# A change to a kernel

A Trainium2 kernel in raw Bass. Each change is traced through the code before it is run; then its result is given, and at the end why.

## The inputs

From the reference program:

~~~python
D_MODEL = 1024
BATCH = 1
SEQ = 512
DEPTH = 1
D_MIX = D_MODEL
D_A = D_MIX // 2
D_B = D_MIX - D_A
HEAD_A = 64
G_A = D_A // HEAD_A
HEAD_B = 64
H_B = D_B // HEAD_B
CHUNK = 128
DECAY_RANK = 64
ICLR_RANK = 64
LN_EPS = 1e-5
GN_EPS = 64e-5
ALPHA = (2 * DEPTH) ** 0.25
BETA = (8 * DEPTH) ** -0.25
N_COLS_A = 3 * D_A
N_COLS_B = 4 * D_B + DECAY_RANK + ICLR_RANK
N_COLS = N_COLS_A + N_COLS_B
DEPTH_2 = 2
N_MIXERS = 2
N_MLA = (DEPTH_2 + 1) // 2
N_HGRN = DEPTH_2 // 2
MLA_HEADS = 8
MLA_Q_LORA = 512
MLA_KV_LORA = 256
MLA_NOPE = 128
MLA_ROPE = 64
MLA_V = 128
ROPE_BASE = 10000.0
ATTN_BLOCK = 128
HGRN_HEADS = 8
HGRN_DK = D_MODEL // HGRN_HEADS
HGRN_DV = D_MODEL // HGRN_HEADS
HGRN_CHUNK = 32
D_FF = 4 * D_MODEL
EPS = 1e-6
_drawn_inputs = setup_inputs
def setup_inputs(seed=0):
    out = dict(first_inputs(seed))
    for name, value in second_inputs(seed + 1).items():
        if name != "x":
            out[name + "_2"] = value
    return out
def setup_inputs(seed=0):
    import zlib
    import numpy as np
    out = dict(_drawn_inputs(seed))
    spreads = {}
    factors = {'ln_v_g': 7.281,
     'ln_v_b': 28.845,
     'gn_g': 4.516,
     'gn_b': 3.895,
     'hgrn_lb_logits_2': 8.0,
     'b_spatial': 3.641}
    for name, (base, spread) in spreads.items():
        noise = np.random.default_rng([zlib.crc32(name.encode()), seed]).standard_normal(out[name].shape)
        drawn = base * np.exp(spread * noise) if base else spread * noise
        out[name] = __import__('jax').numpy.asarray(drawn.astype(out[name].dtype))
    for name, factor in factors.items():
        out[name] = (out[name] * factor).astype(out[name].dtype)
    return out
~~~

## The kernel

This version passes the check below. Parts that the changes do not touch are left out, as marked.

~~~python
from contextlib import ExitStack
import numpy as np
import concourse.bass as bass
from concourse import mybir
F32 = mybir.dt.float32
F32R = mybir.dt.float32r
I32 = mybir.dt.int32
ALU = mybir.AluOpType
ACT = mybir.ActivationFunctionType
AX = mybir.AxisListType.X
P = 128
def block_kernel(nc, x, c, w_ada, b_ada, w_in, mu_b, ln_v_g, ln_v_b, w_spatial, b_spatial, w0, w_up, a0, a_up,
# ... lines 13 to 15 left out
    T, D = x.shape[1], x.shape[2]
    KT = D // P
    TT = T // P
# ... lines 19 to 25 left out
    NQ = FF // D
    HEADS = 8
    NOPE, ROPE = 128, 64
    QL = mla_q_norm.shape[1] // P
    KVL = mla_kv_norm.shape[1] // P
# ... lines 31 to 37 left out
    with ctx:
# ... lines 39 to 41 left out
        def at(name, kb, shape, dt=F32):
            placed[name] = nc.alloc_sbuf_tensor_at(name, shape, dt, offset=base + int(kb * 1024))
            return placed[name]
        def sem(name):
            return ctx.enter_context(nc.semaphore(name))
        WR = at("w_raw", 0, [P, 2, 8, P])
        WH = at("w_high", 8, [P, 2, 8, P], F32R)
        WL = at("w_low", 16, [P, 2, 8, P], F32R)
        XH = at("resid", 24, [P, KT, T])
        AH = at("act_high", 40, [P, KT, T], F32R)
        AL = at("act_low", 56, [P, KT, T], F32R)
        M = at("mix_out", 72, [P, KT, T])
        HH = at("hid_high", 88, [P, KT, T], F32R)
        HL = at("hid_low", 104, [P, KT, T], F32R)
        TMP = [at(f"tmp{n}", 120 + 2 * n, [P, T]) for n in range(6)]
        R1 = at("rstd_a", 132, [P, T])
        R2 = at("rstd_b", 134, [P, T])
# ... lines 59 to 63 left out
        MOD = at("mod", 140.25, [P, 24])
        SMALL = at("small", 140.375, [P, 96])
        CST = at("consts", 140.75, [P, 8])
# ... lines 67 to 103 left out
        S = at("state", 113.25, [P, JA, CH])
# ... lines 105 to 126 left out
        CQ = at("latents", 141, [P, QL + KVL, T])
        CQH = at("latents_high", 153, [P, QL + KVL, T], F32R)
        CQL = at("latents_low", 165, [P, QL + KVL, T], F32R)
        R3 = at("rstd_kv", 187, [P, T])
# ... lines 131 to 136 left out
        PRB = [at(f"probs{n}", (187, 189, 149, 151)[n], [P, T]) for n in range(TT)]
        PT = at("probs_t", 191, [P, 2, TT, P])
        COS = at("cos", 195, [P, T])
        SIN = at("sin", 197, [P, T])
        ANG = at("angle", 199, [P, T])
        ANGK = at("angle_k", 201, [P, T], I32)
        PIX = at("positions_sb", 141, [P, T], I32)
        CMASK = at("causal_mask", 203, [P, P])
        QG = at("hg_q", 141, [P, T])
        FG = at("hg_f", 143, [P, T])
        KG = at("hg_k", 145, [P, T])
        BG = at("hg_b", 147, [P, T])
# ... lines 149 to 174 left out
        LNSQ = at("ln_squares", 88, [P, KT, T])
        BON = at("bonus", 120, [P, JA, T])
        SQP = at("sq_prep", 120, [P, JA, T])
        FC = at("inv_freq_sb", 205, [P, 1])
# ... lines 179 to 184 left out
        PB = [ctx.enter_context(nc.psum_tensor(f"bank{n}", [P, 512], F32)) for n in range(8)]
# ... lines 186 to 219 left out
        V0 = N0 + 5 * HEADS // 2
        F0 = V0 + KT
        G0 = F0 + 2 * KT * NQ
        W0 = G0 + 4 * HEADS
        E0 = W0 + KT
        NJ = E0 + 2 * KT * NQ
        USE = {"in": 0, "out": 1, "mla": 2, "mla_o": 3, 0: 4, 1: 6, "hgrn_o": 8, 2: 9}
        HALF = [slice(0, T // 2), slice(T // 2, T)]
        HALF_T = TT // 2
# ... lines 229 to 234 stand in the diff
            if c == c0 + KT - 1:
                return WHZ, WLZ
            if c == c0 + KT:
                return WHY, WLY
            s = (c + 1) % 2 if c in (c0 + KT + 1, c0 + KT + 2) else c % 2
            return WH[:, s], WL[:, s]
# ... lines 241 to 246 left out
        pos_loaded = sem("pos_loaded")
        ada_loaded = [sem("ada_loaded0"), sem("ada_loaded1")]
        w_loaded = [sem("w_loaded0"), sem("w_loaded1")]
        w_hi, w_lo = sem("w_hi"), sem("w_lo")
        job_done = sem("job_done")
        act_hi, act_lo = sem("act_hi"), sem("act_lo")
# ... lines 253 to 257 left out
        free = {n: sem("free_" + n) for n in ("a", "b", "o", "mi", "h", "mo", "f0", "g", "go", "f1")}
# ... lines 259 to 279 left out
        ln_pe, ln_dve, ln_act = sem("ln_pe"), sem("ln_dve"), sem("ln_act")
        nm_dve, nm_pe, nm_act, nm_sq = sem("nm_dve"), sem("nm_pe"), sem("nm_act"), sem("nm_sq")
        rp_ang, rp_sin = sem("rp_ang"), sem("rp_sin")
# ... lines 283 to 290 left out
        nm_dev, pre_sq, gained = sem("nm_dev"), sem("pre_sq"), sem("gained")
        f_up, f_dn = [sem("free_up0"), sem("free_up1")], [sem("free_dn0"), sem("free_dn1")]
        g_vt, g_vc = sem("g_vt"), sem("g_vc")
        g_sig, g_gate, g_f, g_ln, g_diff, g_exp, g_ops, g_sc, g_at, g_kt, g_inc, g_st, g_out, g_sq, g_ss, g_sd, g_fin = (
            sem("g_" + n) for n in ("sig", "gate", "f", "ln", "diff", "exp", "ops", "sc", "at", "kt", "inc", "st", "out",
# ... lines 296 to 310 left out
        def loads(c):
            return c // 2 + 1 + sum(1 for d in DOUBLE if d <= c and d % 2 == c % 2)
# ... lines 313 to 317 left out
        def add_tile_squares(engine, use, src=M):
# ... lines 319 to 325 left out
        GLN, BLN = MOD[:, 0:KT], MOD[:, KT:2 * KT]
        LAT_BANK = (PB[1], PB[0], PB[4], PB[5], PB[1], PB[0])
        LAT = [QL + k for k in range(KVL)] + list(range(QL))
        RQ, RQS, RQN = (SMALL[:, 32 + TT * n:32 + TT * (n + 1)] for n in range(3))
# ... lines 330 to 354 left out
        def _(sp):
# ... lines 356 to 424 left out
        def _(gp):
# ... lines 426 to 466 left out
                             pattern=[[0, NH], [-1, P]], channel_multiplier=1).then_inc(wsp_masked, 1)
            def low(c0, r=0, kt=8, m=P):
                gp.wait_ge(w_hi, c0 + 1 + r)
# ... lines 470 to 476 stand in the diff
                        .then_inc(act_lo, 1)
            def low_x(c, c0):
                wh, wl = weights(c, c0)
                gp.wait_ge(w_hi, c + 1)
                gp.tensor_tensor(wl[:, :, :], WR[:, c % 2, :, :], wh[:, :, :].bitcast(F32), ALU.subtract)\
                    .then_inc(w_lo, 1)
            def low_half(b, h):
                for k in range(KT):
                    n = (2 * b + h) * KT + k + 1
                    gp.wait_ge(gained, n + KT)
                    gp.wait_ge(act_hi, (USE[b] + h) * KT + k + 1)
                    gp.tensor_tensor(AL[:, k, HALF[h]], M[:, k, HALF[h]], AH[:, k, HALF[h]].bitcast(F32),
                                     ALU.subtract).then_inc(act_lo, 1)
# ... lines 490 to 556 left out
            low(H0 - 1, m=ROPE)
            for g in range(VGRP):
                low(H0 + g)
            low(rope_job(0), kt=QL)
            for n in range(HEADS):
                low(nope_job(n), kt=QL)
                if n and n % 2 == 0:
# ... lines 564 to 576 stand in the diff
            gp.memset(TG[0][:, :], 1.0)
            gp.memset(HRST[:, :], 1.0)
            gp.memset(AT[:, :, :], 0.0)
            low(F0 + 5)
# ... lines 581 to 596 left out
            with gp.Fori(2, HEADS * 2) as i:
                for s in range(2):
                    low(G0 + s, i * 2)
            low_mixer_out(W0)
            boundary(2, W0)
            low_mlp(E0)
            low_x(NJ - 2, NJ - KT)
# ... lines 604 to 628 stand in the diff
                pe.wait_ge(const_ready, 1)
                for signal, n in waits:
                    pe.wait_ge(signal, n)
# ... lines 632 to 655 left out
            def part(c, bank_credit, use, k0, k1, hi=AH, lo=AL):
                if k0 == 0:
                    pe.wait_ge(w_lo, c + 1)
                    pe.wait_ge(*bank_credit)
                for k in range(k0, k1):
                    pe.wait_ge(act_lo, KT * USE[use] + k + 1)
                    for w, a in ((WH, hi), (WH, lo), (WL, hi)):
                        mm = pe.matmul(PB[c % 2][:, :], w[:, c % 2, k, :], a[:, k, :],
                                       start=(k == 0 and w is WH and a is hi), stop=(k == KT - 1 and w is WL))
                if k1 == KT:
                    mm.then_inc(job_done, 1)
# ... lines 667 to 852 left out
            def half_job(c, c0, bank, h, hi, lo, passes, hooks=None, k0=0, k1=KT, first=None, last=None):
                wh, wl = weights(c, c0)
# ... lines 855 to 898 left out
            def head(b, c0, fr, f0, n_act):
                c1 = c0 + KT
                def ready(signal, h):
# ... lines 902 to 921 left out
            def after_head(c0, fr, f0, hook=None):
                c = c0 + KT + 3
                wh, wl = weights(c, c0)
# ... lines 925 to 947 left out
            norms = [0]
# ... lines 949 to 982 left out
            def step(n, o):
# ... lines 984 to 1005 left out
                def nope(k0, k1):
                    c = nope_job(n)
                    if k0 == 0:
                        pe.wait_ge(w_lo, c + 1)
# ... lines 1010 to 1016 left out
                    if k1 == QL:
                        mm.then_inc(job_done, 1)
# ... lines 1019 to 1062 left out
                if n is None:
                    part(V0 + 1, (free["mo"], 2), "mla_o", 2, 4)
                if o is not None:
                    values(3)
            mla_pipeline(step)
            part(V0 + 1, (free["mo"], 2), "mla_o", 4, KT - 1)
            part(V0, (free["mo"], 1), "mla_o", KT - 1, KT)
# ... lines 1070 to 1076 stand in the diff
            tail(0, V0, free["mo"], 0, squares_at(0), AH, AL)
            head(0, V0, free["mo"], 0, squares_at(0))
            def mlp(l, j0, c_before, fr_before, f0_before):
                def up(q, i0):
                    with pe.Fori(i0, KT // 2) as i:
                        for s in range(2):
                            job(j0 + s, q * 2 * KT + i * 2, f_up[l], q * KT + i * 2 + s + 1)
                def down(q, last=False):
                    hold((f_up[l], q * KT + KT + 1))
                    for s in range(2):
                        job(j0 + KT + s, q * 2 * KT, f_dn[l], q * KT + s + 1, hi=HH, lo=HL,
                            ready=(m_hidlo, q * KT + l * NQ * KT) if s == 0 else None)
# ... lines 1089 to 1102 left out
                pe.wait_ge(nm_dve, norms[0])
# ... lines 1104 to 1106 left out
                mm.then_inc(nm_pe, 1)
# ... lines 1108 to 1117 left out
            def hgrn(n, o, second=False):
                if second:
                    pe.wait_ge(w_lo, G0 + 5)
# ... lines 1121 to 1124 left out
                    mm.then_inc(job_done, 1)
# ... lines 1126 to 1188 left out
                mm.then_inc(g_vt, 1)
            hgrn(0, None)
            hgrn(1, 0, second=True)
# ... lines 1192 to 1199 stand in the diff
            mlp(1, E0, W0, free["go"], 0)
            tail(3, NJ - KT, f_dn[1], LAST_DN, squares_at(3), HH, HL)
            def turn_out(h, k0, k1):
                for k in range(k0, k1):
# ... lines 1204 to 1220 left out
        def _(act):
# ... lines 1222 to 1225 left out
            def high(c0, r=0, kt=8, m=P):
                act.wait_ge(w_loaded[c0 % 2], loads(c0) * 16 + r * 8)
                if c0 >= 2:
                    act.wait_ge(job_done, c0 - 1 + r)
                act.activation(WH[:, c0 % 2, 0:kt, 0:m], WR[:, c0 % 2, 0:kt, 0:m], ACT.Copy).then_inc(w_hi, 1)
            for k in range(KT):
                act.wait_ge(x_turned, k + 1)
                act.activation(XH[:, k, :], PB[k % 6][:, :], ACT.Copy).then_inc(x_read, 1)
# ... lines 1234 to 1238 left out
            for k in range(KT):
                act.activation(AH[:, k, :], XH[:, k, :], ACT.Identity, scale=MOD[:, KT + k:KT + k + 1],
                               bias=MOD[:, k:k + 1]).then_inc(act_hi, 1)
            for i in range(3 * JA):
                if i:
                    high(A0 + i + 1)
                act.wait_ge(job_done, A0 + i + 1)
# ... lines 1246 to 1267 left out
            def shifted(n):
                high(B0 + n + 1)
                act.wait_ge(job_done, B0 + n + 1)
# ... lines 1271 to 1305 left out
            def step(k1, s1, k2, s2, k3, s3):
                if k1 is not None:
# ... lines 1308 to 1318 left out
                    act.activation(X1T[:, :, :].rearrange(flat), PB[2][:, 0:JA * CH], ACT.Copy).then_inc(pw_act, 1)
# ... lines 1320 to 1326 left out
                if k1 is not None:
                    act.wait_ge(mv_done, k1 + 1)
                    act.activation(ZS[s1][:, :, :].rearrange(flat), PB[0][:, 0:JA * CH], ACT.Copy).then_inc(mv_read, 1)
                if k1 is not None:
                    act.wait_ge(pw_pe, k1 * 4 + 2)
                    act.activation(X1T[:, :, :].rearrange(flat), PB[2][:, 0:JA * CH], ACT.Copy).then_inc(pw_act, 1)
                if k2 is not None:
                    act.wait_ge(in_pe, k2 * 4 + 3)
                    act.activation(F2[:, :, :].rearrange(flat), PB[5][:, 0:JA * CH], ACT.Copy).then_inc(in_act, 1)
# ... lines 1336 to 1340 left out
                if k1 is not None:
                    act.wait_ge(pw_pe, k1 * 4 + 3)
                    act.activation(X1T[:, :, :].rearrange(flat), PB[2][:, 0:JA * CH], ACT.Copy).then_inc(pw_act, 1)
# ... lines 1344 to 1352 left out
            for k in range(KT):
# ... lines 1354 to 1356 left out
                act.activation(AH[:, k, :], src, ACT.Copy).then_inc(act_hi, 1)
            act.wait_ge(act_lo, 8 * (USE["out"] + 1))
            act.dma_start(PIX[:, :], positions[0].partition_broadcast(P)).then_inc(pos_loaded, 16)
            for h in range(2):
                act.dma_start(FC[h * ROPE:(h + 1) * ROPE, :], inv_freq).then_inc(pos_loaded, 16)
            def square_centred(k):
# ... lines 1363 to 1366 left out
                act.activation(LNSQ[:, k, :], M[:, k, :], ACT.Square).then_inc(ln_sq, 1)
            for k in range(2, 6):
                high(O0 + k)
            for k in range(3):
                square_centred(k)
# ... lines 1372 to 1379 stand in the diff
            high(I0)
# ... lines 1381 to 1386 stand in the diff
            act.activation(PB[5][:, :], R2[:, :], ACT.Exp, scale=-0.5).then_inc(ln_act, 1)
            norms, squares = [0], [0]
            def squares_of(src, n, ready, first):
                for k in range(n):
                    squares[0] += 1
                    if ready is not None:
                        act.wait_ge(ready, first + k)
                    act.wait_ge(nm_sq, squares[0])
                    act.activation(TMP[(squares[0] - 1) % 2][:, :], src[:, k, :], ACT.Square).then_inc(nm_act, 1)
            def rstd_of(n, dst, bank, eps=3):
                norms[0] += 1
                act.wait_ge(nm_pe, norms[0])
                act.activation(dst[:, :], PB[bank][:, :], ACT.Ln, scale=1.0 / n, bias=CST[:, eps:eps + 1])
                act.drain()
                act.activation(dst[:, :], dst[:, :], ACT.Exp, scale=-0.5).then_inc(nm_dev, 1)
            def pre_norm_of_mla():
                for k in range(KT):
# ... lines 1404 to 1418 stand in the diff
            def square_latent(j):
                squares_of(CQ[:, LAT[j]:LAT[j] + 1, :], 1, free["mi"], 3 + j)
            square_latent(0)
            high(I0 + 3)
# ... lines 1423 to 1429 stand in the diff
                act.wait_ge(cq_hi, k + 1)
                latent_high(QL + k)
# ... lines 1432 to 1442 stand in the diff
            def values_copied(g):
                for t in range(TT):
                    if t < TT - 1:
                        act.wait_ge(g_vt, g * (TT - 1) + t + 1)
                    else:
                        act.wait_ge(job_done, H0 + g + 1)
                    act.activation(VALL[:, t, g * 4 * P:(g + 1) * 4 * P], PB[4 + t][:, :], ACT.Copy).then_inc(g_vc, 1)
            values_copied(0)
# ... lines 1451 to 1459 stand in the diff
                    act.wait_ge(h_mx, o * TT + q + 1)
                    act.activation(PRB[q][:, 0:w], PB[SBANK[q]][:, 0:w], ACT.Exp, scale=RQS[:, q:q + 1],
                                   bias=SMALL[:, 8 + q:9 + q], accum_out=SMALL[:, 16 + q:17 + q])
                    act.drain()
                    act.sem_inc(h_exp, 1)
                def turned(q):
                    act.wait_ge(h_pt, o * TT + q + 1)
                    act.activation(PT[:, q % 2, 0:q + 1, :].rearrange("p b s -> p (b s)"),
                                   PB[4 + q % 2][:, 0:(q + 1) * P], ACT.Copy).then_inc(h_ptr, 1)
# ... lines 1469 to 1476 left out
                else:
                    high(key_job(n), kt=KVL)
                if o is not None:
                    exponentials(0)
                    exponentials(1)
                    exponentials(2)
# ... lines 1483 to 1488 stand in the diff
                    act.activation(QN[n % 2][:, :], PB[c % 2][:, :], ACT.Copy).then_inc(h_q, 1)
                if even and n:
                    high(key_job(n), kt=KVL)
# ... lines 1492 to 1495 left out
                if n is not None:
                    if n + 1 < HEADS:
                        high(nope_job(n + 1), kt=QL)
                    else:
                        high(V0)
                    c = key_job(n)
                    act.wait_ge(job_done, c + 1)
# ... lines 1503 to 1508 stand in the diff
                        .then_inc(act_hi, 1)
            mla_pipeline(step)
            def high_x(c, c0, done=None):
                act.wait_ge(w_loaded[c % 2], loads(c) * 16)
                if done is not None:
                    act.wait_ge(job_done, done)
                act.activation(weights(c, c0)[0][:, :, :], WR[:, c % 2, :, :], ACT.Copy).then_inc(w_hi, 1)
            outs = [0]
            def square_out(k, cols, bank=None):
# ... lines 1518 to 1520 left out
                act.wait_ge(nm_sq, squares[0] + (0 if bank is None else 1))
                dst = TMP[(squares[0] - 1) % 2] if bank is None else bank
                act.activation(dst[:, cols], M[:, k, cols], ACT.Square).then_inc(nm_act, 1)
            def boundary(b, c0, gains, scaled=False, prefetched=True):
                whole = slice(0, T)
                last = gains is None
                def dev(h):
# ... lines 1528 to 1531 left out
                    else:
                        for t in range(h * HALF_T, (h + 1) * HALF_T):
                            act.activation(DEVC[:, t:t + 1], PB[2][:, t:t + 1], ACT.Sqrt, scale=PRES[:, t:t + 1],
                                           bias=CST[:, 3:4])
                    act.drain()
                    act.sem_inc(hf_dev, 1)
                def spread(h, k0, k1):
                    if last:
                        return
                    for k in range(k0, k1):
                        act.wait_ge(resid_ready, (2 * b + h + 1) * KT + k + 1)
                        act.activation(M[:, k, HALF[h]], XH[:, k, HALF[h]], ACT.Copy, scale=gain(*gains, k))\
                            .then_inc(gained, 1)
                        act.activation(AH[:, k, HALF[h]], XH[:, k, HALF[h]], ACT.Copy, scale=gain(*gains, k))\
                            .then_inc(act_hi, 1)
# ... lines 1547 to 1553 stand in the diff
                        high_x(c0 + KT - 2, c0)
                    square_out(k, whole)
                high_x(c0 + KT - 1, c0)
                square_out(WHOLE, HALF[0], PB[5])
# ... lines 1558 to 1578 left out
                for k in range(KT):
                    act.wait_ge(act_lo, (USE[b] + 1) * KT + k + 1)
                    act.activation(M[:, k, :], XH[:, k, :], ACT.Square).then_inc(pre_sq, 1)
            boundary(0, V0, (0, 2))
            def mlp(l, j0):
# ... lines 1584 to 1598 left out
                def hidden(q, i, s, bank=None):
                    act.wait_ge(job_done, j0 + 1 + s + q * 2 * KT + i * 2)
# ... lines 1601 to 1615 left out
                if l == 0:
                    act.wait_ge(lb_diff, 1)
                    act.activation(LBS[:, HEADS:3 * HEADS], LBS[:, HEADS:3 * HEADS], ACT.Exp).then_inc(lb_exp, 1)
                with act.Fori(1, NQ - 1) as q:
                    up(q)
                    down(q)
                up(NQ - 1)
# ... lines 1623 to 1629 stand in the diff
                else:
                    act.wait_ge(g_sc, o + 1)
                    act.activation(KDT[:, :, :].rearrange("p t d -> p (t d)"), PB[3][:, :], ACT.Copy)\
                        .then_inc(g_kt, 1)
                if n is not None:
# ... lines 1635 to 1639 left out
                    act.activation(TG[2][:, :], FG[:, :], ACT.Ln).then_inc(g_ln, 1)
# ... lines 1641 to 1644 left out
                if o is not None:
                    act.wait_ge(g_out, o + 1)
                    if not second:
                        act.wait_ge(act_lo, 8 * USE["hgrn_o"] + o)
# ... lines 1649 to 1652 left out
                if n is not None:
                    act.wait_ge(g_diff, n + 1)
                    act.activation(QREL[:, :], LREL[:, :], ACT.Exp)
                    act.activation(KREL[:, :], LREL[:, :], ACT.Exp, scale=-1.0)
                    act.activation(KDEC[:, :], TG[0][:, :], ACT.Exp)
                    act.activation(QDEC[:, :], BG[:, :], ACT.Exp)
                    act.activation(EBL[:, :], BG[:, :].rearrange("p (c t) -> p c t", t=HC)[:, :, HC - 1], ACT.Exp)
                    act.drain()
# ... lines 1661 to 1666 stand in the diff
                    act.drain()
# ... lines 1668 to 1673 stand in the diff
                        .then_inc(g_vc, 1)
                    if o is not None:
                        high(G0 + 5, n * 4)
                if o is not None:
                    act.wait_ge(g_fin, o + 1)
                    act.activation(HH[:, bass.ds(o, 1), :], OG[:, :].rearrange("p (a t) -> p a t", a=1), ACT.Copy)\
                        .then_inc(act_hi, 1)
            hgrn(0, None)
            hgrn(1, 0, second=True)
# ... lines 1683 to 1688 stand in the diff
                for a in range(2):
                    act.wait_ge(out_t, 2 * h + a + 1)
                    for t in range(HALF_T if h == 0 else 1):
                        act.activation(OTOK[:, HALF_T * h + t, a * T:(a + 1) * T], OUTB[2 * a + t][:, :], ACT.Copy)\
                            .then_inc(out_h if a == 0 else out_r, 1)
        @block.vector
        def _(dve):
# ... lines 1696 to 1699 left out
            def tt(out_, a, b, op):
                return dve.tensor_tensor(out_, a, b, op)
            def stt(out_, a, sc, b, op0, op1):
                return dve.scalar_tensor_tensor(out=out_, in0=a, scalar=sc, in1=b, op0=op0, op1=op1)
            def after(signal, n=1):
                dve.drain()
                dve.sem_inc(signal, n)
            MUL, ADD, SUB = ALU.mult, ALU.add, ALU.subtract
# ... lines 1708 to 1734 left out
            for k in range(KT):
# ... lines 1736 to 1738 left out
                dve.wait_ge(act_hi, k + 1)
                tt(AL[:, k, :], t[:, :], AH[:, k, :].bitcast(F32), SUB).then_inc(act_lo, 1)
# ... lines 1741 to 1928 left out
            dve.wait_ge(job_done, O0)
# ... lines 1930 to 1943 left out
            def low_out(k):
                src = U[:, k, :] if k < JA else CS[:, k - JA, :]
                dve.wait_ge(act_hi, 8 * USE["out"] + k + 1)
                tt(AL[:, k, :], src, AH[:, k, :].bitcast(F32), SUB).then_inc(act_lo, 1)
# ... lines 1948 to 1965 left out
            def out_tile(k):
                dve.wait_ge(job_done, O0 + k + 1)
# ... lines 1968 to 1985 left out
            dve.wait_ge(ln_pe, 1)
# ... lines 1987 to 1989 left out
            out_tile(3)
            for k in range(3):
# ... lines 1992 to 2015 stand in the diff
                add_square(k)
            out_tile(5)
# ... lines 2018 to 2026 left out
            out_tile(7)
            dve.sem_inc(free["mi"], 2)
# ... lines 2029 to 2050 stand in the diff
            def rstd_ready():
                devs[0] += 1
                dve.wait_ge(nm_dev, devs[0])
            outs = [0]
            def boundary(b, c0, fr, layer, which, adding=False):
                whole = slice(0, T)
                inner = HALF_T * P
                def evict(k, cols, bank):
# ... lines 2059 to 2064 left out
                    dve.sem_inc(fr, 1)
                    dve.sem_inc(mx_out, 1)
                def add_square(cols, first=False, bank=None):
# ... lines 2068 to 2070 left out
                    if first:
                        dve.tensor_copy(SQA[:, cols], t[:, cols]).then_inc(nm_sq, 1)
                    else:
                        tt(SQA[:, cols], t[:, cols], SQA[:, cols], ADD).then_inc(nm_sq, 1)
                    dve.drain()
                def rstd(h):
# ... lines 2077 to 2079 left out
                    dve.sem_inc(nm_sq, 1)
# ... lines 2081 to 2089 left out
                def residual(h, k0, k1):
                    for k in range(k0, k1 + 1):
                        if k < k1:
                            tt(PB[4][:, HALF[k % 2]], M[:, k, HALF[h]], PB[3][:, HALF[h]], MUL)
                        if k > k0:
                            stt(XH[:, k - 1, HALF[h]], PB[4][:, HALF[(k - 1) % 2]], gain(layer, which, k - 1),
                                XH[:, k - 1, HALF[h]], MUL, ADD)
                        dve.drain()
                        if k > k0:
                            dve.sem_inc(resid_ready, 1)
                for k in range(WHOLE):
                    dve.wait_ge(job_done, c0 + k + 1)
# ... lines 2102 to 2104 left out
                for k in range(WHOLE, KT):
                    dve.wait_ge(half_done, SPLIT * b + k - WHOLE + 1)
# ... lines 2107 to 2115 left out
                dve.wait_ge(job_done, c0 + WHOLE + 1)
# ... lines 2117 to 2119 left out
                dve.wait_ge(job_done, c0 + KT - 1)
# ... lines 2121 to 2123 left out
                dve.wait_ge(job_done, c0 + KT)
# ... lines 2125 to 2127 left out
            def rope(dst, src, a, b):
                hf, rows = ROPE // 2, src.shape[0]
                for r in range(0, rows, ROPE):
                    tt(b[r:r + hf, :], src[r + hf:r + ROPE, :], SIN[r + hf:r + ROPE, :], MUL)
                    tt(b[r + hf:r + ROPE, :], src[r:r + hf, :], SIN[r:r + hf, :], MUL)
                tt(a[0:rows, :], src, COS[0:rows, :], MUL)
                dve.drain()
# ... lines 2135 to 2147 stand in the diff
                if j in (KVL - 1, QL + KVL - 1):
# ... lines 2149 to 2155 stand in the diff
                k = LAT[j]
                dve.wait_ge(cqh_ready, j + 1)
                stt(CQL[:, k, :], CQ[:, k, :], col("q_norm", k) if k < QL else col("kv_norm", k - QL),
                    CQH[:, k, :].bitcast(F32), MUL, SUB).then_inc(cq_lo, 1)
            latent(0)
            latent(1)
# ... lines 2162 to 2178 stand in the diff
            for k in range(QL, QL + KVL):
                tt(CQ[:, k, :], CQ[:, k, :], R3[:, :], MUL)
                after(cq_hi)
# ... lines 2182 to 2208 stand in the diff
            dve.tensor_scalar(RQN, RQ, -SCALE, None, MUL)
            dve.sem_inc(h_or, 1)
            dve.wait_ge(const_pool, 2)
            def step(n, o):
                def row_max(q):
# ... lines 2214 to 2220 left out
                    tt(SMALL[:, 8 + q:9 + q], SMALL[:, q:q + 1], RQN[:, q:q + 1], MUL).then_inc(h_mx, 1)
# ... lines 2222 to 2237 left out
                if n is not None and n % 2 == 0:
                    c = rope_job(n)
                    dve.wait_ge(job_done, c + 1)
                    rope(QR[n // 2 % 2][:, :], rope_bank(n)[:, :], TMP[4], TMP[5])
                    after(h_r)
                if o is not None:
                    dve.wait_ge(act_hi, o + 8 * USE["mla_o"] + 1)
                    tt(AL[:, o:o + 1, :], PB[6][:, :].rearrange("p (a t) -> p a t", a=1),
                       AH[:, o:o + 1, :].bitcast(F32), SUB)
# ... lines 2247 to 2252 stand in the diff
            l0, l1 = col("lb", 0, n), col("lb", n, n)
            tt(LBS[:, 0:n], l0, l1, ALU.max)
            dve.drain()
            tt(LBS[:, n:2 * n], l0, LBS[:, 0:n], SUB)
            tt(LBS[:, 2 * n:3 * n], l1, LBS[:, 0:n], SUB)
            after(lb_diff)
# ... lines 2259 to 2274 left out
            def mlp(l, j0):
# ... lines 2276 to 2278 left out
                def up(q):
                    with dve.Fori(0, KT // 2) as i:
                        for s in range(2):
# ... lines 2282 to 2286 left out
                            tt(HL[:, bass.ds(i * 2 + s, 1), :], TMP[4 + s][:, :].rearrange("p (a t) -> p a t", a=1),
                               HH[:, bass.ds(i * 2 + s, 1), :].bitcast(F32), SUB).then_inc(m_hidlo, 1)
                def down(q, first):
                    with dve.Fori(0, KT // 2) as i:
                        for s in range(2):
                            dve.wait_ge(job_done, q * 2 * KT + i * 2 + j0 + KT + s + 1)
# ... lines 2293 to 2302 left out
                dve.wait_ge(nm_pe, 4 + 2 * l)
# ... lines 2304 to 2322 left out
            def hgrn(n, o, second=False):
                def scaled(j, dst):
                    dve.wait_ge(job_done, n * 4 + G0 + j + 1)
                    bank = head_bank(G0, j) if o is None else PB[4] if second and j == 0 else PB[(G0 + j) % 2]
# ... lines 2327 to 2387 left out
            dve.sem_inc(free["go"], 2)
# ... lines 2389 to 2419 left out
~~~

## The check

Each version is built for the chip and then run in the instruction-level simulator with its race detector on. The run must end, and the outputs must be finite and agree with the reference within bounds. A version can fail by a data race, a semaphore race, a deadlock, NaN or inf, wrong values, a read of memory that it has not written, or a refusal by the build. The simulator fills memory that was never written with NaN and refuses most reads of bytes that still belong to an earlier tile. The race detector takes semaphore waits and drains, with what follows from them, as order. Queue order serves between TensorE's matmuls and transposes, except in the row-tile case below; on another engine it does not order a compute instruction's write after an earlier compute instruction's read, whatever the distance. It also counts as data races, when nothing orders them, two engines on one PSUM bank and 32-partition quadrant, reads included; two matmuls from different row tiles of one tiling mode into one bank and quadrant; and two Pool instructions in which different Q7 cores both read or both write the same 16 partitions, the cores being counted from each operand's start partition. A wait on an engine's compute instruction covers its earlier compute instructions. Most reads of SBUF or PSUM bytes last written under another tensor's name are refused, padding included.

## Change 1, to the kernel above

~~~diff
--- before.py
+++ after.py
@@ -229,6 +229,9 @@
         SPLIT = 3
         WHOLE = KT - SPLIT
         OUTB = [PB[6], PB[7], PB[0], PB[1]]
+        SPARE = {c0 + 2 + n: (at(f"w_high_s{c0}_{n}", kb + 8 * n, [P, 8, P], F32R),
+                              at(f"w_low_s{c0}_{n}", kb + 8 * n + 4, [P, 8, P], F32R))
+                 for c0, kb in ((V0, 88), (W0, 40)) for n in range(2)}
         def weights(c, c0):
             if c == c0 + KT - 2 or c == c0 + KT + 3:
                 return WHX, WLX
@@ -470,7 +473,8 @@
                 gp.tensor_tensor(WL[:, c0 % 2, 0:kt, 0:m], WR[:, c0 % 2, 0:kt, 0:m],
                                  WH[:, c0 % 2, 0:kt, 0:m].bitcast(F32), ALU.subtract).then_inc(w_lo, 1)
             def low_of_gained(norm, use):
-                for k in range(KT):
+                gp.wait_ge(act_lo, KT * USE[use] + 1)
+                for k in range(1, KT):
                     gp.wait_ge(gained, KT * norm + k + 1)
                     gp.wait_ge(act_hi, KT * USE[use] + k + 1)
                     gp.tensor_tensor(AL[:, k, :], LNSQ[:, k, :], AH[:, k, :].bitcast(F32), ALU.subtract)\
@@ -564,13 +568,21 @@
                     low(rope_job(n), kt=QL)
                 low(key_job(n), kt=KVL)
             def low_mixer_out(c0):
-                with gp.Fori(0, KT // 2 - 1) as i:
-                    for s in range(2):
-                        low(c0 + s, i * 2)
+                low(c0)
+                low(c0 + 1)
+                low_spare(c0 + 2)
+                low_spare(c0 + 3)
+                low(c0 + 4)
+                low(c0 + 5)
             def low_mlp(c0, i0=2):
                 with gp.Fori(i0, NQ * KT - 1) as i:
                     for s in range(2):
                         low(c0 + s, i * 2)
+            def low_spare(c):
+                wh, wl = SPARE[c]
+                gp.wait_ge(w_hi, c + 1)
+                gp.tensor_tensor(wl[:, :, :], WR[:, c % 2, :, :], wh[:, :, :].bitcast(F32), ALU.subtract)\
+                    .then_inc(w_lo, 1)
             low_mixer_out(V0)
             boundary(0, V0)
             low(F0 + 4)
@@ -604,25 +616,19 @@
             low_x(NJ - 1, NJ - KT)
         @block.tensor
         def _(pe):
-            def job(c0, r, fr, n, kt=8, m=P, hi=AH, lo=AL, k0=0, token_major=False, ready=None, bank=None):
+            def job(c0, r, fr, n, kt=8, m=P, hi=AH, lo=AL, k0=0, ready=None, bank=None,
+                    spare=None):
                 s = c0 % 2
                 bank = bank or PB[s]
+                wh, wl = spare or (WH[:, s], WL[:, s])
                 pe.wait_ge(w_lo, c0 + 1 + r)
                 pe.wait_ge(fr, n)
-                if not token_major:
-                    for k in range(kt):
-                        if ready is not None:
-                            pe.wait_ge(ready[0], ready[1] + k + 1)
-                        for w, a in ((WH, hi), (WH, lo), (WL, hi)):
-                            mm = pe.matmul(bank[0:m, :], w[:, s, k, 0:m], a[:, k0 + k, :],
-                                           start=(k == 0 and w is WH and a is hi), stop=(k == kt - 1 and w is WL))
-                else:
-                    for t in range(TT):
-                        for k in range(kt):
-                            for w, a in ((WH, hi), (WH, lo), (WL, hi)):
-                                mm = pe.matmul(PB[s][:, t * P:(t + 1) * P], a[:, k0 + k, t * P:(t + 1) * P],
-                                               w[:, s, k, :], start=(k == 0 and w is WH and a is hi),
-                                               stop=(k == kt - 1 and w is WL))
+                for k in range(kt):
+                    if ready is not None:
+                        pe.wait_ge(ready[0], ready[1] + k + 1)
+                    for n_, (w, a) in enumerate(((wh, hi), (wh, lo), (wl, hi))):
+                        mm = pe.matmul(bank[0:m, :], w[:, k, 0:m], a[:, k0 + k, :],
+                                       start=(k == 0 and n_ == 0), stop=(k == kt - 1 and n_ == 2))
                 mm.then_inc(job_done, 1)
             def hold(*waits):
                 waits = [(signal, pe.to_reg(n)) for signal, n in waits]
@@ -1070,7 +1076,7 @@
             part(V0 + 1, (free["mo"], 2), "mla_o", KT - 1, KT)
             def whole_jobs(c0, fr, f0, hi, lo):
                 for k in range(2, WHOLE):
-                    job(c0 + k, 0, fr, f0 + k + 1, hi=hi, lo=lo)
+                    job(c0 + k, 0, fr, f0 + k + 1, hi=hi, lo=lo, spare=SPARE.get(c0 + k))
             def squares_at(n):
                 return QL + KVL + 11 * n + WHOLE + SPLIT
             whole_jobs(V0, free["mo"], 0, AH, AL)
@@ -1192,8 +1198,9 @@
             with pe.Fori(2, HEADS) as h:
                 hgrn(h, h - 1)
             hgrn(None, HEADS - 1)
+            part(W0 + 1, (free["go"], 2), "hgrn_o", 4, KT - 1, HH, HL)
             part(W0, (free["go"], 1), "hgrn_o", KT - 1, KT, HH, HL)
-            part(W0 + 1, (free["go"], 2), "hgrn_o", 4, KT, HH, HL)
+            part(W0 + 1, (free["go"], 2), "hgrn_o", KT - 1, KT, HH, HL)
             whole_jobs(W0, free["go"], 0, HH, HL)
             tail(2, W0, free["go"], 0, squares_at(2), HH, HL)
             head(2, W0, free["go"], 0, squares_at(2))
@@ -1372,8 +1379,6 @@
             high(O0 + 6)
             square_centred(3)
             high(O0 + 7)
-            act.wait_ge(rp_ang, 1)
-            act.activation(SIN[:, :], ANG[:, :], ACT.Sin).then_inc(rp_sin, 1)
             square_centred(4)
             act.activation(SMALL[:, 44:44 + TT], CST[:, 3:4].broadcast_to([P, TT]), ACT.Ln)
             square_centred(5)
@@ -1381,6 +1386,8 @@
             square_centred(6)
             high(I0 + 1)
             square_centred(KT - 1)
+            act.wait_ge(ln_pe, 2)
+            act.activation(R1[:, :], PB[3][:, :], ACT.Square, scale=1.0 / D).then_inc(ln_act, 1)
             act.wait_ge(ln_dve, 3)
             act.activation(R2[:, :], R2[:, :], ACT.Ln, bias=CST[:, 0:1])
             act.drain()
@@ -1404,15 +1411,16 @@
                     act.wait_ge(resid_ready, k + 1)
                     act.activation(AH[:, k, :], M[:, k, :], ACT.Identity, scale=GLN[:, k:k + 1],
                                    bias=BLN[:, k:k + 1]).then_inc(act_hi, 1)
-                    act.activation(LNSQ[:, k, :], M[:, k, :], ACT.Identity, scale=GLN[:, k:k + 1],
-                                   bias=BLN[:, k:k + 1]).then_inc(gained, 1)
+                    if k:
+                        act.activation(LNSQ[:, k, :], M[:, k, :], ACT.Identity, scale=GLN[:, k:k + 1],
+                                       bias=BLN[:, k:k + 1]).then_inc(gained, 1)
                 for k in range(KT):
                     act.wait_ge(act_lo, KT * USE["mla"] + k + 1)
                     act.activation(LNSQ[:, k, :], M[:, k, :], ACT.Square, scale=col("ln_g", k), bias=col("ln_b", k))\
                         .then_inc(pre_sq, 1)
             pre_norm_of_mla()
             high(I0 + 2)
-            rstd_of(D, R1, 2)
+            norms[0] += 1
             def latent_high(k):
                 g = col("q_norm", k) if k < QL else col("kv_norm", k - QL)
                 act.activation(CQH[:, k, :], CQ[:, k, :], ACT.Copy, scale=g).then_inc(cqh_ready, 1)
@@ -1423,7 +1431,13 @@
             square_latent(1)
             high(I0 + 4)
             square_latent(2)
-            rstd_of(KVL * P, R3, 3)
+            norms[0] += 1
+            act.wait_ge(nm_pe, norms[0])
+            act.activation(R3[:, :], PB[3][:, :], ACT.Ln, scale=1.0 / (KVL * P))
+            act.activation(R1[:, :], PB[2][:, :], ACT.Ln, scale=1.0 / D, bias=CST[:, 3:4])
+            act.drain()
+            act.activation(R3[:, :], R3[:, :], ACT.Exp, scale=-0.5).then_inc(nm_dev, 1)
+            act.activation(R1[:, :], R1[:, :], ACT.Exp, scale=-0.5).then_inc(nm_dev, 1)
             high(I0 + 5)
             square_latent(3)
             for k in range(KVL):
@@ -1432,11 +1446,12 @@
             latent_high(0)
             latent_high(1)
             high(I0 + 6)
-            act.wait_ge(rp_ang, 2)
-            act.activation(COS[:, :], ANG[:, :], ACT.Sin).then_inc(rp_sin, 1)
             square_latent(4)
             latent_high(2)
             high(H0)
+            act.wait_ge(rp_ang, 1)
+            act.activation(SIN[:, :], ANG[:, :], ACT.Sin).then_inc(rp_sin, 1)
+            act.activation(COS[:, :], COS[:, :], ACT.Sin).then_inc(rp_sin, 1)
             square_latent(5)
             latent_high(3)
             high(H0 + 1)
@@ -1451,9 +1466,12 @@
             high(N0, kt=QL)
             norms[0] += 1
             act.wait_ge(nm_pe, norms[0])
-            act.activation(RQ, PB[2][:, 0:TT], ACT.Sqrt, scale=1.0 / (QL * P), bias=CST[:, 3:4]).then_inc(nm_dev, 1)
+            act.activation(RQ, PB[2][:, 0:TT], ACT.Sqrt, scale=1.0 / (QL * P)).then_inc(nm_dev, 1)
             act.sem_inc(h_q, 1)
             values_copied(1)
+            def high_spare(c):
+                act.wait_ge(w_loaded[c % 2], loads(c) * 16)
+                act.activation(SPARE[c][0][:, :, :], WR[:, c % 2, :, :], ACT.Copy).then_inc(w_hi, 1)
             def step(n, o):
                 def exponentials(q):
                     w = (q + 1) * P
@@ -1483,6 +1501,8 @@
                     turned(0)
                     turned(1)
                     exponentials(3)
+                if n is None:
+                    high_spare(V0 + 2)
                 if n is not None:
                     c = nope_job(n)
                     act.wait_ge(job_done, c + 1)
@@ -1503,6 +1523,8 @@
                     act.activation(KN[n % 2][:, :], PB[c % 2][:, :], ACT.Copy).then_inc(h_q, 1)
                 if o is not None and n is not None and not even:
                     turned(3)
+                if n is None:
+                    high_spare(V0 + 3)
                 if o is not None:
                     act.wait_ge(h_o, o + 1)
                     act.activation(AH[:, o:o + 1, :], PB[6][:, :].rearrange("p (a t) -> p a t", a=1), ACT.Copy)\
@@ -1547,7 +1569,10 @@
                 for k in range(WHOLE):
                     if k == 0 and not prefetched:
                         high(c0 + 1)
-                    if 0 < k < WHOLE - 1:
+                    if c0 + 2 in SPARE:
+                        if k == WHOLE - 3:
+                            high(c0 + WHOLE - 1)
+                    elif 0 < k < WHOLE - 1:
                         high(c0 + 1 + k)
                     if k == WHOLE - 2:
                         high(c0 + WHOLE)
@@ -1623,7 +1648,7 @@
                 boundary(1 + 2 * l, j0 + 2 * KT * NQ - KT, (1, 0) if l == 0 else None, scaled=True, prefetched=False)
             mlp(0, F0)
             high(G0 + 4)
-            rstd_of(D, R1, 2)
+            norms[0] += 1
             def hgrn(n, o, second=False):
                 if o is None:
                     high(G0 + 5)
@@ -1661,6 +1686,8 @@
                     act.sem_inc(g_exp, 1)
                 if n is not None and o is not None:
                     high(G0 + 4, n * 4)
+                if n is None:
+                    act.activation(SMALL[:, 44:45], CST[:, 3:4], ACT.Ln)
                 if o is not None:
                     act.wait_ge(g_ss, o + 1)
                     act.activation(OSD[:, :], PB[7][:, :], ACT.Ln, scale=1.0 / P, bias=CST[:, 3:4])
@@ -1668,6 +1695,9 @@
                     act.activation(OSD[:, :], OSD[:, :], ACT.Exp, scale=-0.5).then_inc(g_sd, 1)
                     act.wait_ge(free["g"], o * 4 + 6)
                     act.activation(GG[:, :], TG[3][:, :], ACT.Silu).then_inc(g_gate, 1)
+                if n is None:
+                    act.wait_ge(job_done, W0)
+                    high_spare(W0 + 2)
                 if n is not None:
                     act.wait_ge(g_vt, n + 1 + VGRP * (TT - 1))
                     act.activation(VG[:, :, :].rearrange("p t d -> p (t d)"), PB[7][:, :], ACT.Copy)\
@@ -1683,6 +1713,7 @@
             with act.Fori(2, HEADS) as h:
                 hgrn(h, h - 1)
             hgrn(None, HEADS - 1)
+            high_spare(W0 + 3)
             boundary(2, W0, (1, 2))
             mlp(1, E0)
             for h in range(2):
@@ -1992,24 +2023,6 @@
                 centred(M[:, k, :]).then_inc(ln_sub, 1)
             for k in range(5, KT):
                 centred(XH[:, k, :])
-            dve.wait_ge(pos_loaded, 48)
-            dve.tensor_copy(ANG[:, :], PIX[:, :])
-            dve.drain()
-            dve.tensor_scalar(ANG[:, :], ANG[:, :], FC[:, 0:1], None, MUL)
-            dve.drain()
-            dve.tensor_scalar(ANGK[:, :], ANG[:, :], float(1 / (2 * np.pi)), None, MUL)
-            dve.drain()
-            dve.tensor_copy(SIN[:, :], ANGK[:, :])
-            dve.drain()
-            hi1 = 6.28125
-            hi2 = float(np.float32(2 * np.pi - hi1))
-            hi2 = float(np.frombuffer((np.frombuffer(np.float32(hi2).tobytes(), np.uint32) & np.uint32(0xFFFFF000))
-                                      .tobytes(), np.float32)[0])
-            for part in (hi1, hi2, float(2 * np.pi - hi1 - hi2)):
-                stt(ANG[:, :], SIN[:, :], -part, ANG[:, :], MUL, ADD)
-                dve.drain()
-            dve.tensor_scalar(ANG[:, :], ANG[:, :], -3.1415925, 3.1415925, ALU.max, ALU.min)
-            after(rp_ang)
             out_tile(4)
             for k in (1, 2):
                 add_centred(k)
@@ -2029,22 +2042,29 @@
             dve.wait_ge(ln_pe, 2)
             def less_mean(k):
                 stt(M[:, k, :], PB[3][:, :], -1.0 / D, M[:, k, :], MUL, ADD)
-            dve.tensor_scalar(R1[:, :], PB[3][:, :], 1.0 / D, None, MUL)
-            dve.drain()
-            stt(R1[:, :], PB[3][:, :], 1.0 / D, R1[:, :], MUL, MUL)
-            dve.drain()
+            dve.wait_ge(ln_act, 1)
             dve.wait_ge(ln_pe, 3)
             stt(R2[:, :], PB[4][:, :], 1.0 / D, R1[:, :], MUL, SUB)
             after(ln_dve)
             for k in range(4):
                 less_mean(k)
             dve.drain()
-            dve.wait_ge(ln_act, 1)
+            dve.wait_ge(ln_act, 2)
             for k in range(KT):
                 tt(M[:, k, :], M[:, k, :], PB[5][:, :], MUL).then_inc(resid_ready, 1)
-                if k + 4 < KT:
-                    less_mean(k + 4)
-                dve.drain()
+                if 0 < k < KT - 3:
+                    less_mean(k + 3)
+                if k == 1:
+                    dve.wait_ge(act_hi, KT * USE["mla"] + 1)
+                    tt(AL[:, 0, :], LNSQ[:, 0, :], AH[:, 0, :].bitcast(F32), SUB).then_inc(act_lo, 1)
+                dve.drain()
+                if k == 0:
+                    dve.tensor_scalar(LNSQ[:, 0, :], M[:, 0, :], GLN[:, 0:1], BLN[:, 0:1], MUL, ADD)\
+                        .then_inc(gained, 1)
+                    dve.drain()
+                if k == KT - 4:
+                    less_mean(KT - 1)
+                    dve.drain()
             def residual(k):
                 dve.tensor_scalar(XH[:, k, :], M[:, k, :], col("ln_g", k), col("ln_b", k), MUL, ADD)
             squares, devs = [0], [0]
@@ -2135,13 +2155,16 @@
                 return tt(dst, a[0:rows, :], b[0:rows, :], ADD)
             dve.sem_inc(nm_sq, 2)
             add_tile_squares(dve, 0, LNSQ)
-            rstd_ready()
+            EPS = 1e-6
+            dve.wait_ge(nm_pe, 1)
+            dve.tensor_scalar(R2[:, :], PB[2][:, :], EPS / D, EPS * EPS, MUL, ADD)
+            dve.drain()
             def latent_square(j):
                 squares[0] += 1
                 dve.wait_ge(nm_act, squares[0])
                 t, total = TMP[(squares[0] - 1) % 2], (SQK if j < KVL else SQA)
                 if j in (0, KVL):
-                    dve.tensor_copy(total[:, :], t[:, :]).then_inc(nm_sq, 1)
+                    stt(total[:, :], R2[:, :], float(QL if j else KVL), t[:, :], MUL, ADD).then_inc(nm_sq, 1)
                 else:
                     tt(total[:, :], total[:, :], t[:, :], ADD).then_inc(nm_sq, 1)
                 dve.drain()
@@ -2149,7 +2172,7 @@
                     dve.sem_inc(nm_dve, 1)
             def latent(j):
                 dve.wait_ge(job_done, I0 + j + 1)
-                tt(CQ[:, LAT[j], :], LAT_BANK[j][:, :], R1[:, :], MUL)
+                dve.tensor_copy(CQ[:, LAT[j], :], LAT_BANK[j][:, :])
                 dve.drain()
                 dve.sem_inc(free["mi"], 1)
             def latent_low(j):
@@ -2162,17 +2185,6 @@
             latent_square(0)
             latent_square(1)
             latent(2)
-            for k in range(0, 3):
-                residual(k)
-            dve.wait_ge(rp_sin, 1)
-            dve.tensor_scalar(ANG[:, :], ANG[:, :], float(np.pi / 2), None, ADD)
-            dve.drain()
-            dve.tensor_scalar(COS[:, :], ANG[:, :], float(np.pi), float(-2 * np.pi), ALU.is_gt, MUL)
-            dve.drain()
-            tt(ANG[:, :], ANG[:, :], COS[:, :], ADD)
-            dve.drain()
-            dve.tensor_scalar(ANG[:, :], ANG[:, :], -3.1415925, 3.1415925, ALU.max, ALU.min)
-            after(rp_ang)
             latent_square(2)
             latent(3)
             rstd_ready()
@@ -2182,27 +2194,50 @@
             latent_square(3)
             for j in range(4):
                 latent_low(j)
-            for k in range(3, 5):
-                residual(k)
+            dve.wait_ge(pos_loaded, 48)
+            dve.tensor_copy(ANG[:, :], PIX[:, :])
+            dve.drain()
+            dve.tensor_scalar(ANG[:, :], ANG[:, :], FC[:, 0:1], None, MUL)
+            dve.drain()
+            dve.tensor_scalar(ANGK[:, :], ANG[:, :], float(1 / (2 * np.pi)), None, MUL)
+            dve.drain()
+            dve.tensor_copy(SIN[:, :], ANGK[:, :])
+            dve.drain()
             latent(4)
             latent_square(4)
             latent_low(4)
-            for k in range(5, KT):
-                residual(k)
+            hi1 = 6.28125
+            hi2 = float(np.float32(2 * np.pi - hi1))
+            hi2 = float(np.frombuffer((np.frombuffer(np.float32(hi2).tobytes(), np.uint32) & np.uint32(0xFFFFF000))
+                                      .tobytes(), np.float32)[0])
+            for part in (hi1, hi2, float(2 * np.pi - hi1 - hi2)):
+                stt(ANG[:, :], SIN[:, :], -part, ANG[:, :], MUL, ADD)
+                dve.drain()
+            dve.tensor_scalar(ANG[:, :], ANG[:, :], -3.1415925, 3.1415925, ALU.max, ALU.min)
+            dve.drain()
+            dve.tensor_scalar(COS[:, :], ANG[:, :], float(np.pi / 2), None, ADD)
+            dve.drain()
+            dve.tensor_scalar(TMP[3][:, :], COS[:, :], float(np.pi), float(-2 * np.pi), ALU.is_gt, MUL)
+            dve.drain()
+            tt(COS[:, :], COS[:, :], TMP[3][:, :], ADD)
+            dve.drain()
+            dve.tensor_scalar(COS[:, :], COS[:, :], -3.1415925, 3.1415925, ALU.max, ALU.min)
+            after(rp_ang)
             latent(5)
-            for r in (ROPE // 2, ROPE + ROPE // 2):
-                dve.tensor_scalar(SIN[r:r + ROPE // 2, :], SIN[r:r + ROPE // 2, :], -1.0, None, MUL)
             latent_square(5)
             latent_low(5)
             dve.wait_ge(rp_sin, 2)
+            for r in (ROPE // 2, ROPE + ROPE // 2):
+                dve.tensor_scalar(SIN[r:r + ROPE // 2, :], SIN[r:r + ROPE // 2, :], -1.0, None, MUL)
+            dve.drain()
+            rstd_ready()
             dve.wait_ge(job_done, H0)
             tt(TMP[2][0:ROPE, :], PB[(H0 - 1) % 2][0:ROPE, :], R1[0:ROPE, :], MUL)
             dve.drain()
             rope(KR[0:ROPE, :], TMP[2][0:ROPE, :], TMP[4], TMP[5])
             tt(KR[ROPE:P, :], TMP[4][0:ROPE, :], TMP[5][0:ROPE, :], ADD)
             after(kr_ready)
-            devs[0] += 1
-            dve.wait_ge(nm_dev, devs[0])
+            rstd_ready()
             dve.reciprocal(RQ, RQ)
             dve.drain()
             dve.tensor_scalar(RQS, RQ, SCALE, None, MUL)
@@ -2247,6 +2282,9 @@
                     dve.drain()
                     dve.sem_inc(act_lo, 1)
                     dve.sem_inc(h_or, 1)
+                if n is not None and n % 2:
+                    residual(n - 1)
+                    residual(n)
             dve.sem_inc(free["mo"], 2)
             mla_pipeline(step)
             n = HEADS
~~~

### Trace

1. Hunks in order.
 - SPARE: four pairs of [P, 8, P] tensors, at 88..104 KiB for V0 and 40..56 KiB for W0.
 - `low_of_gained`: GpSimd skips tile 0 and waits on `act_lo`.
 - `low_mixer_out` unrolled, `low_spare` added: `w_hi`, `w_lo`.
 - PE `job` loses its token-major path and gains `spare`. `whole_jobs` passes it.
 - PE `part` order at W0+1 split at KT-1.
 - ScalarE: Sin moved; R1 = Square(PB[3]/D) with `ln_act`; tile 0 of LNSQ dropped; two `rstd_of(D, R1, 2)` calls become `norms[0] += 1`; R3 and R1 computed together; Sin of SIN and COS after `high(H0)`; RQ loses its eps bias; `high_spare` calls; one extra Ln.
 - VectorE: the position and angle block moved from the layer norm to after `latent(3)`; R1 square removed; normalising loop changed; latents unscaled with an R2 eps term; `residual` moved into the MLA step.

2. SPARE space. One tensor is 8*128*4 = 4096 bytes per partition, so n = 0 takes 88..96 and n = 1 takes 96..104, exactly HH. For W0 the pairs take 40..56, exactly AH. W0's jobs use HH and HL as activations, and AH is rewritten by `spread` only after `resid_ready`. Each pair is written by `high_spare` and `low_spare` under its own name before the job waits `w_lo`. Other tenants of 88..104 in the MLA steps are in lines left out.

3. Does splitting `part` at W0+1 keep its accumulation? Calls cover k 4..6 and then 7, with W0's last k between, in the other bank (`PB[c % 2]`). `job_done` still rises W0 first, W0+1 second. Closed by `if k1 == KT`.

4. Layer norm mean square. ScalarE waits `ln_pe` 2, reads PB[3], writes R1 and raises `ln_act` to 1. VectorE waits `ln_act` 1 before touching R1 or PB[3], so the two engines do not share the bank. The Exp into PB[5] is now increment 2, and the wait became 2. The order holds.

5. The normalising loop with KT = 8. `if 0 < k < KT - 3: less_mean(k + 3)` runs for k = 1, 2, 3, 4 and serves tiles 4, 5, 6, 7. At k = 4, after the drain, `if k == KT - 4: less_mean(KT - 1)` serves tile 7 again. Does another line make the second one necessary? Tiles 0 to 3 are served before the loop and 4 to 7 inside it, so tile 7 loses `PB[3]/D` twice. That is finite and wrong, its size set by the remaining mean; it raises nothing at this point.
 Tile 0 itself: LNSQ[0] is written and drained at k = 0, and AL[0] is formed at k = 1 after `act_hi`; consistent.

6. The eps algebra. R2 = (EPS/D)*sum + EPS², that is EPS*(ms + EPS). Adding QL or KVL times R2 on each of 128 partitions, then dividing by QL*P or KVL*P, adds R2 to the mean square of the raw latents. This equals normalising by R1 first. `nm_dev` now rises for R3, R1, RQ, and three `rstd_ready()` calls take 1, 2, 3 in that order. PB[2] is read by ScalarE after `nm_pe` 2, which depends on VectorE squares that follow its own PB[2] read. Closed.

7. The moved position block. Where are the positions? `PIX = at("positions_sb", 141, [P, T], I32)`: 512*4 = 2048 bytes, 141..143 KiB. `CQ = at("latents", 141, [P, QL + KVL, T])`: slice 0 is the same 141..143 KiB.
 With QL = 512/128 = 4 and KVL = 256/128 = 2, `LAT = [4, 5, 0, 1, 2, 3]`.
 - `latent(0)` writes CQ slice 4 (149..151).
 - `latent(1)` writes slice 5 (151..153).
 - `latent(2)` writes slice 0, 141..143, by `dve.tensor_copy(CQ[:, LAT[j], :], LAT_BANK[j][:, :])`.
 - `latent(3)` writes slice 1.
 Only after `latent(3)` and four `latent_low` calls come `dve.wait_ge(pos_loaded, 48)` and `dve.tensor_copy(ANG[:, :], PIX[:, :])`.
 In the old code both lines stood before `out_tile(4)`, long before any latent, so the bytes were dead when CQ arrived.

8. What orders the load of PIX with the write in `latent(2)`? The load is `act.dma_start(PIX[:, :], ...).then_inc(pos_loaded, 16)`; its end is told only by `pos_loaded`. The Trainium skill's DMA page says the completion semaphore is the ordering a kernel author has. Before `latent(2)` the printed VectorE lines wait on `job_done`, `nm_pe`, `nm_act` and the like, none of which the load increments. ScalarE issued it, but issue is not completion, so waiting on later ScalarE work covers the issue only. The removed wait was the one that gave the order. No other printed line waits on `pos_loaded`. Thus the DMA write of 141..143 and the VectorE write of the same bytes are unordered: a data race.

9. Second consequence. Even with the load landed, the copy into ANG reads bytes last written under `latents`, which the check refuses. It comes later in VectorE's order than the write in `latent(2)`, so the race is met first.

10. The second `rstd_of(D, R1, 2)`, before `hgrn`, also became a bare counter step. `nm_dev` would then stop at 3 and R1 would keep its MLA value. The VectorE consumer is in lines left out, so a hang or wrong values there is likely but not shown. It comes much later.

11. `residual` in odd steps n = 1, 3, 5, 7 covers tiles 0..7, each once, reading M and writing XH before boundary 0. No fault shows.

12. Ranking. The overlap of PIX and CQ slice 0 is certain on every schedule and is met at `latent(2)`, before the refused read of PIX, the later loss of R1, and any comparison that would show tile 7's doubled mean. The forecast is a data race between the positions load and the latent write, with the refused stale read as the nearest alternative.

Verdict before the run: it fails with a data race (chance of passing: 2 in 100).

### Result

The version failed with a data race.

~~~text
RaceCondition: Single-core race (core 0)
WRITE(latents_144) without proper synchronization with prior op WRITE(positions_sb_166) that updates pos_loaded to 16, but this WRITE only waited on pos_loaded >= 0. The prior op is SDMA packets on HWDGE queue of Activation (qActDynamicHW) engines 0,1,2,3,4,5,6,7,8,9,10,11,12,13,14,15 (#1 on engine 0).
Prior Instruction I-8780 : ACT DMACopy wait:S[act_lo]>=16 out=[dt.int32@positions_sb_166_set:[[512, 128], [1, 512]]] in=[dt.int32@in_positions_2_set:[[0, 128], [1, 512]]] queue=qActDynamicHW mode=Copy oob_is_err=True cce_op=AluOpType.bypass single_packet=False ant_dge_precooked=True  update:S[pos_loaded]+=16
Current Instruction I-11455 : DVE TensorCopy wait:S[job_done]>=40 out=[dt.float32@latents_144_set:[[3072, 128], [1, 512]]] in=[dt.float32@bank4_set:[[512, 128], [1, 512]]] 
~~~

## Trying a fix

Steps 7 and 8 found it: `positions_sb_166` is PIX, current DVE I-11455 is `latent(2)` reading bank4, prior ACT I-8780 its load. Its wait and copy must precede that write. The patch also mends steps 5 (tile 7) and 10 (R1, likely still read).

~~~diff
--- before.py
+++ after.py
@@ -1649,5 +1649,5 @@
             mlp(0, F0)
             high(G0 + 4)
-            norms[0] += 1
+            rstd_of(D, R1, 2)
             def hgrn(n, o, second=False):
                 if o is None:
@@ -2063,7 +2063,4 @@
                         .then_inc(gained, 1)
                     dve.drain()
-                if k == KT - 4:
-                    less_mean(KT - 1)
-                    dve.drain()
             def residual(k):
                 dve.tensor_scalar(XH[:, k, :], M[:, k, :], col("ln_g", k), col("ln_b", k), MUL, ADD)
@@ -2185,4 +2182,7 @@
             latent_square(0)
             latent_square(1)
+            dve.wait_ge(pos_loaded, 48)
+            dve.tensor_copy(ANG[:, :], PIX[:, :])
+            dve.drain()
             latent(2)
             latent_square(2)
@@ -2195,7 +2195,4 @@
             for j in range(4):
                 latent_low(j)
-            dve.wait_ge(pos_loaded, 48)
-            dve.tensor_copy(ANG[:, :], PIX[:, :])
-            dve.drain()
             dve.tensor_scalar(ANG[:, :], ANG[:, :], FC[:, 0:1], None, MUL)
             dve.drain()
~~~

The wait for 48 orders all three loads before `latent(2)`, and the drain ends the read of PIX before CQ slice 0 is written. ANG was live this early in the old kernel. Tile 7 now loses its mean once. The restored `rstd_of` brings `nm_dev` back to 4, as before the change. The remaining risk is the left-out tenants of 88 to 104 KiB beside SPARE, and left-out waits on `ln_act` or `w_hi`. Chance of passing: 72 in 100.

The patched version passed the check.

The pass confirms that the early wait and copy cure the race. The drained copy also ends the need for PIX before slice 0 is overwritten. Only the first part of the angle block returns in front of `latent(2)`; the rest stays late. The pair could equally stand before `latent(0)`. The tile 7 and `rstd_of` hunks were not tested alone; the latter rests on left-out VectorE lines. The patched version was not run on a chip.

## Why change 1 failed

The deciding rule is on the Trainium skill's DMA page: the completion semaphore is the ordering a kernel author has, and its full count tells that the DMA has landed. Before the change the wait on `pos_loaded` and the copy out of PIX both stood before `out_tile(4)`, ahead of every latent. The wait ordered the load before the later writes, and the copy used up its data.

A chip is harmed too by the code alone: wherever the load lands first, ANG is computed from latent bits read as int32 positions (not run).

The trace in hindsight. The forecast was right by the right cause. Steps 7 and 8 decided it, and both hold. Step 5's doubled `less_mean` on tile 7 recounts correctly, and the patched version removes it; its effect alone is not run. Step 10's dropped `rstd_of` is restored there too, but its harm rested on left-out VectorE lines and is not run. Step 9's read of latent bytes is not run, and the earlier copy of PIX removes it. Steps 2 and 10 leaned on left-out lines, as they say. The first result settles only the race; the second shows that the patched version as a whole passes.

To carry over. When a wait and the read of a DMA-loaded buffer are moved later, compare the buffer's byte range with every tensor written in the stretch they were moved across: the moved wait may also have ordered those writes, and the data must now survive until the later read.
